# A change to a kernel

A Trainium2 kernel in Tile. Each change is traced through the code before it is run; then its result is given, and at the end why.

## The inputs

From the reference program:

~~~python
D_MODEL = 2048
BATCH = 1
SEQ = 512
DEPTH = 1
N_META = 16
EPS = 1e-6
D_MIX = D_MODEL
GLA_WIDTH = D_MIX // 4
GLA_HEADS = 4
GLA_DV = GLA_WIDTH // GLA_HEADS
GLA_DK = GLA_DV // 2
GLA_RANK = 16
GLA_TAU = 16.0
GLA_CHUNK = 64
DIFF_WIDTH = D_MIX // 4
DIFF_HEADS = 4
DIFF_DV = DIFF_WIDTH // DIFF_HEADS
DIFF_DQK = DIFF_DV // 2
Q_BLOCK = 128
N_BUCKETS = 32
MAX_DISTANCE = 128
SSD_WIDTH = D_MIX // 2
SSD_HEADDIM = 64
SSD_HEADS = SSD_WIDTH // SSD_HEADDIM
SSD_GROUPS = 2
SSD_STATE = 128
SSD_CONV = 5
SSD_CHUNK = 128
SSD_CONV_DIM = SSD_WIDTH + 2 * SSD_GROUPS * SSD_STATE
IN_SIZES = (
    GLA_HEADS * GLA_DK, GLA_HEADS * GLA_DK, GLA_WIDTH, GLA_WIDTH, 2 * GLA_RANK,
    2 * DIFF_HEADS * DIFF_DQK, 2 * DIFF_HEADS * DIFF_DQK, DIFF_WIDTH, DIFF_WIDTH,
    SSD_WIDTH, SSD_CONV_DIM, 2 * SSD_HEADS,
)
IN_TOTAL = sum(IN_SIZES)
kernel_name = 'hybrid_gla_diffattn_ssd_encoder'
_first_inputs = setup_inputs
_narrow_inputs = setup_inputs
~~~

The reference program's inputs, by name, type and shape:

~~~text
x: float32 [1, 512, 2048]
meta_tokens: float32 [16, 2048]
rel_bias: float32 [32, 4]
final_norm_w: float32 [2048]
norm_w: float32 [1, 2048]
w_in: float32 [1, 2048, 6208]
w_out: float32 [1, 2048, 2048]
gla_wa2: float32 [1, 2, 16, 256]
gla_ba: float32 [1, 2, 256]
gla_norm_w: float32 [1, 128]
diff_lambda: float32 [1, 4, 64]
diff_norm_w: float32 [1, 128]
conv_w: float32 [1, 5, 1536]
conv_b: float32 [1, 1536]
ssd_A_log: float32 [1, 2, 16]
ssd_dt_bias: float32 [1, 2, 16]
ssd_D: float32 [1, 16]
ssd_norm_w: float32 [1, 1024]
~~~

## The kernel

This version passes the check below.

~~~python
from contextlib import ExitStack
import math
import concourse.bass as bass
import concourse.tile as tile
from concourse import mybir
from concourse._compat import with_exitstack
F32 = mybir.dt.float32
F32R = mybir.dt.float32r
U32 = mybir.dt.uint32
AF = mybir.ActivationFunctionType
ALU = mybir.AluOpType
AX = mybir.AxisListType
PSUM = bass.MemoryType.PSUM
DRAM = bass.MemoryType.DRAM
P = 128
NM = 16
S = 512
L = NM + S
HA = NM + 2 * P
HB = L - HA
HL = L // 2
D = 2048
KT = D // P
EPS = 1e-6
NC = 4
C_GQ, C_GK, C_GV, C_GG, C_CODE = 0, 256, 512, 1024, 1536
C_DQ, C_DK, C_DV, C_DG = 1568, 2080, 2592, 3104
C_Z, C_X, C_B, C_C, C_DT = 3616, 4640, 5664, 5920, 6176
NTAB = 1040
LAMBDA_INIT = 0.8 - 0.6 * math.exp(-0.3 * 0)
M_ID, M_LE, M_GE, M_ONE, M_DU, M_GT, M_LT, M_LEC, M_GEC = range(9)
def mm(nc, out, lhsT, rhs, start=True, stop=True):
    nc.tensor.matmul(out, lhsT=lhsT, rhs=rhs, start=start, stop=stop)
@with_exitstack
def encoder_kernel(ctx, tc, x, meta, rel_bias, final_norm_w, norm_w, w_in, w_out, gla_wa2, gla_ba,
                   gla_norm_w, diff_lambda, diff_norm_w, conv_w, conv_b, A_log, dt_bias, ssd_D,
                   ssd_norm_w, masks, umask, onehot, pick, out):
    nc = tc.nc
    ctx.enter_context(nc.allow_low_precision(reason="operands split exactly into two float32r parts"))
    ctx.enter_context(nc.allow_non_contiguous_dma(reason="small parameter rows"))
    const = ctx.enter_context(tc.tile_pool(name="const", bufs=1))
    upool = ctx.enter_context(tc.tile_pool(name="upool", bufs=1))
    wpool = ctx.enter_context(tc.tile_pool(name="wpool", bufs=2))
    wk = ctx.enter_context(tc.tile_pool(name="wk", bufs=1))
    small = ctx.enter_context(tc.tile_pool(name="small", bufs=4))
    dram = ctx.enter_context(tc.tile_pool(name="dram", bufs=1, space=DRAM))
    ps_m = ctx.enter_context(tc.tile_pool(name="ps_m", bufs=4, space=PSUM))
    ps_b = ctx.enter_context(tc.tile_pool(name="ps_b", bufs=4, space=PSUM))
    def pm():
        return ps_m.tile([P, 512], F32, name="pm", tag="pm")
    def pb():
        return ps_b.tile([P, 512], F32, name="pb", tag="pb")
    BUFS = {"ya": 12, "o": 8, "st": 12, "ev": 4, "w": 8}
    def slot(tag, shape=None, dt=F32, name=None):
        return wk.tile(shape or [P, 532], dt, name=name or tag, tag=tag, bufs=BUFS[tag])
    def cpy(out, in_, **kw):
        nc.scalar.activation(out, in_, AF.Copy, **kw)
    tt = nc.vector.tensor_tensor
    ts_ = nc.vector.tensor_scalar
    stt = nc.vector.scalar_tensor_tensor
    gtt = nc.gpsimd.tensor_tensor
    xv = x.rearrange("b (t p) d -> (b t) p d", p=P)
    xt = {}
    def load_x(t):
        for j in range(4):
            xt[t, j] = slot("ya" if t < 2 else "o", [P, 512], name="xt")
            nc.sync.dma_start(xt[t, j], xv[t][:, j * 512:(j + 1) * 512])
    warm = const.tile([P, 1], F32, name="warm")
    nc.vector.memset(warm, 0.0)
    nc.scalar.activation(warm, warm, AF.Exp)
    for i in range(2):
        mt = wpool.tile([P, 1024], F32, name="mt", tag="whi" if i else "wlo")
        nc.sync.dma_start(mt[0:NM], meta[:, i * 1024:(i + 1) * 1024])
        for j in range(2):
            xt[4, 2 * i + j] = mt[:, j * 512:(j + 1) * 512]
    load_x(0)
    mtile = const.tile([P, 5, P], F32, name="masks")
    nc.sync.dma_start(mtile[:, M_ID], masks[M_ID])
    ident = mtile[:, M_ID, :]
    load_x(1)
    vecs = slot("st", [92, P], name="vecs")
    nc.sync.dma_start(vecs[0:16], norm_w.rearrange("o (k p) -> (o k) p", p=P))
    nc.sync.dma_start(vecs[16:76], conv_w.rearrange("o k (j p) -> (o k j) p", p=P))
    nc.sync.dma_start(vecs[76:88], conv_b.rearrange("o (j p) -> (o j) p", p=P))
    nc.sync.dma_start(vecs[88:92].rearrange("h (z k) -> h z k", z=2),
                        gla_ba.rearrange("o z (h k) -> (o h) z k", h=4))
    mhalf = const.tile([P, 8], F32, name="mhalf")
    nc.gpsimd.memset(mhalf, -0.5)
    def rstd(ss, n, cols, rows=P):
        v = small.tile([P, 8], F32, name="rs_v", tag="rs_v")
        r = small.tile([P, 8], F32, name="rs_r", tag="rs_r")
        ts_(v[0:rows, 0:cols], ss, 1.0 / n, EPS, ALU.mult, ALU.add)
        gtt(r[0:rows, 0:cols], v[0:rows, 0:cols], mhalf[0:rows, 0:cols], ALU.pow)
        return r
    def wtile(shape, dt, name, tag):
        if tag is None:
            return wpool.tile(shape, dt, name=name, tag=name)
        return slot(tag, shape, dt, name=name)
    def wsplit(parts, shape, raw_tag=None, tag=None):
        raw = wtile(shape, F32, "wraw", raw_tag)
        for dst, src in parts(raw):
            nc.sync.dma_start(dst, src)
        hi = wtile(shape, F32R, "whi", tag)
        lo = wtile(shape, F32R, "wlo", tag)
        with tc.high_priority():
            cpy(hi, raw)
            tt(lo, raw, hi.bitcast(F32), ALU.subtract)
        return hi, lo
    win = w_in.rearrange("o (k p) c -> p (o k) c", p=P)
    wout = w_out.rearrange("o (k p) c -> p (o k) c", p=P)
    def t1_weights(c0, nk, tag):
        out_ = []
        for k0 in range(0, KT, 8):
            raw = wpool.tile([P, 8, P], F32, name="wraw")
            nc.sync.dma_start(raw, win[:, k0:k0 + 8, c0:c0 + P])
            for i in range(0, 8, nk):
                hi = slot(tag, [P, nk, P], F32R, name="whi")
                lo = slot(tag, [P, nk, P], F32R, name="wlo")
                cpy(hi, raw[:, i:i + nk])
                tt(lo, raw[:, i:i + nk], hi.bitcast(F32), ALU.subtract)
                out_.append((hi, lo))
        return out_
    def t1_half(acc, ws, hf):
        nk = KT // len(ws)
        o, us = (acc[0][:, 0:HA], slice(0, HA)) if hf == 0 else (acc[1][:, 0:HB], slice(HA, L))
        for k in range(KT):
            hi, lo = ws[k // nk]
            for n, (wt, ur) in enumerate(((hi, uh[k]), (hi, ul[k]), (lo, uh[k]))):
                mm(nc, o, wt[:, k % nk, :], ur[:, us], k == 0 and n == 0, k == KT - 1 and n == 2)
    def t1(cols, tokens=True):
        acc = (pm(), pm()) if tokens else (pm(),)
        for kc in range(2):
            ks = slice(kc * 8, kc * 8 + 8)
            c0 = cols[0][0]
            hi, lo = wsplit(lambda raw: [(raw, win[:, ks, c0:c0 + P])], [P, 8, P])
            for kk in range(8):
                k = kc * 8 + kk
                for n, (wt, ur) in enumerate(((hi, uh[k]), (hi, ul[k]), (lo, uh[k]))):
                    first = k == 0 and n == 0
                    last = k == KT - 1 and n == 2
                    if tokens:
                        mm(nc, acc[0][:, 0:HA], wt[:, kk, :], ur[:, 0:HA], first, last)
                        mm(nc, acc[1][:, 0:HB], wt[:, kk, :], ur[:, HA:L], first, last)
                    else:
                        mm(nc, acc[0], wt[:, kk, :], ur[:, NM:L], first, last)
        return acc if tokens else acc[0]
    def take(dst, acc, rows=slice(0, P), **kw):
        cpy(dst[rows, 0:HA], acc[0][rows, 0:HA], **kw)
        cpy(dst[rows, HA:L], acc[1][rows, 0:HB], **kw)
    def t2(src, c0, ah, al, off, order=tuple(range(KT)), nk=2):
        acc = [pm() for _ in range(NC)]
        for n in range(0, KT, nk):
            k0 = order[n]
            hi, lo = wsplit(lambda raw: [(raw, src[:, k0:k0 + nk, c0:c0 + 512])], [P, nk, 512])
            for t in range(NC):
                ts = slice(off + t * P, off + (t + 1) * P)
                for kk in range(nk):
                    k = k0 + kk
                    first = n == 0 and kk == 0
                    last = n == KT - nk and kk == nk - 1
                    mm(nc, acc[t], ah[k][:, ts], hi[:, kk, :], first, False)
                    mm(nc, acc[t], ah[k][:, ts], lo[:, kk, :], False, False)
                    mm(nc, acc[t], al[k][:, ts], hi[:, kk, :], False, last)
        return acc
    def v4(ap):
        return ap.rearrange("p (a b) -> p a b", a=4)
    uh = [upool.tile([P, L], F32R, name=f"uh{k}", tag=f"uh{k}") for k in range(KT)]
    ul = [upool.tile([P, L], F32R, name=f"ul{k}", tag=f"ul{k}") for k in range(KT)]
    b_w = t1_weights(C_B, 4, "st")
    comb_w = []
    for k0 in (0, 8):
        raw = slot("ev", [P, 8, 64], name="wraw")
        for i, c0 in enumerate((C_CODE, C_DT)):
            nc.sync.dma_start(raw[:, :, 32 * i:32 * i + 32], win[:, k0:k0 + 8, c0:c0 + 32])
        w_ = wpool.tile([P, 8, P], F32R, name="whi")
        cpy(w_[:, :, 0:64], raw)
        tt(w_[:, :, 64:P], raw, w_[:, :, 0:64].bitcast(F32), ALU.subtract)
        comb_w.append(w_)
    load_x(2)
    load_x(3)
    def comb_half(acc, hf):
        o, us = (acc[0][:, 0:HA], slice(0, HA)) if hf == 0 else (acc[1][:, 0:HB], slice(HA, L))
        for k in range(KT):
            for n, ur in enumerate((uh[k], ul[k])):
                mm(nc, o, comb_w[k // 8][:, k % 8, :], ur[:, us], k == 0 and n == 0, k == KT - 1 and n == 1)
    vt = const.tile([P, 92], F32, name="vt")
    pv = pb()
    nc.tensor.transpose(pv[:, 0:92], vecs, ident[0:92, 0:92])
    nc.vector.tensor_copy(vt, pv[:, 0:92])
    nw = vt[:, 0:16]
    gba = vt[:, 88:92]
    def normalize(t):
        rows = NM if t == 4 else P
        ss = small.tile([P, 1], F32, name="ss")
        ssq = small.tile([P, 5], F32, name="ssq", bufs=5)
        nc.gpsimd.memset(ssq[:, 4:5], EPS)
        for j in range(4):
            scr = slot("w")
            if j < (2 if t < 2 else 3):
                nc.scalar.activation(scr[0:rows, 0:512], xt[t, j][0:rows], AF.Square, scale=D ** -0.5,
                                     accum_out=ssq[0:rows, j:j + 1])
            else:
                nc.vector.tensor_tensor_reduce(scr[0:rows, 0:512], xt[t, j][0:rows], xt[t, j][0:rows], 1.0 / D, 0.0,
                                               ALU.mult, ALU.add, ssq[0:rows, j:j + 1])
        nc.vector.tensor_reduce(ss[0:rows], ssq[0:rows], AX.X, ALU.add)
        r = small.tile([P, 1], F32, name="r")
        gtt(r[0:rows], ss[0:rows], mhalf[0:rows, 0:1], ALU.pow)
        for j in range(4):
            if j == 3:
                cpy(xt[t, j][0:rows], xt[t, j][0:rows], scale=r[0:rows, 0:1])
            else:
                ts_(xt[t, j][0:rows], xt[t, j][0:rows], r[0:rows, 0:1], None, ALU.mult)
    def features(parts, us):
        for k in range(KT):
            pt = pb()
            n = 0
            for t in parts:
                rows = NM if t == 4 else P
                nc.tensor.transpose(pt[:, n:n + rows], xt[t, k // 4][0:rows, (k % 4) * P:(k % 4 + 1) * P],
                                    ident[0:rows, 0:rows])
                n += rows
            cpy(uh[k][:, us], pt[:, 0:n], scale=nw[:, k:k + 1])
            stt(ul[k][:, us], pt[:, 0:n], nw[:, k:k + 1], uh[k][:, us].bitcast(F32), ALU.mult, ALU.subtract)
    for t in (4, 0, 1):
        normalize(t)
    features((4, 0, 1), slice(0, HA))
    comb_ps, b_ps = (pm(), pm()), (pm(), pm())
    t1_half(b_ps, b_w, 0)
    comb_half(comb_ps, 0)
    for t in (2, 3):
        normalize(t)
    features((2, 3), slice(HA, L))
    t1_half(b_ps, b_w, 1)
    comb_half(comb_ps, 1)
    ut = const.tile([P, P], U32, name="umask")
    nc.sync.dma_start(ut, umask)
    row32 = const.tile([P, 80], F32, name="row32")
    nc.sync.dma_start(row32[:, 0:32], dt_bias.rearrange("o z h -> o (z h)").broadcast_to([P, 32]))
    nc.sync.dma_start(row32[:, 32:64], A_log.rearrange("o z h -> o (z h)").broadcast_to([P, 32]))
    nc.sync.dma_start(row32[:, 64:80], ssd_D.broadcast_to([P, 16]))
    gn = const.tile([P, 2, P], F32, name="gn")
    nc.sync.dma_start(gn[:, 0], gla_norm_w.broadcast_to([P, P]))
    nc.sync.dma_start(gn[:, 1], diff_norm_w.broadcast_to([P, P]))
    ts_(gn[:, 0], gn[:, 0], 0.5, None, ALU.mult)
    ts_(gn[:, 1], gn[:, 1], 1.0 - LAMBDA_INIT, 0.5, ALU.mult, ALU.mult)
    nc.sync.dma_start(mtile[:, 1:5], masks[1:5].rearrange("m p q -> p m q"))
    mstr = slot("w", [P, 4, P], name="mstr")
    nc.sync.dma_start(mstr, masks[5:9].rearrange("m p q -> p m q"))
    pks = slot("w", [P, 32], name="pks")
    nc.sync.dma_start(pks, pick.rearrange("p z h -> p (z h)"))
    pkr = const.tile([P, 32], F32R, name="pkr")
    cpy(pkr, pks)
    cwx = const.tile([P, 5, 8], F32, name="cwx")
    cwb = const.tile([P, 5, 4], F32, name="cwb")
    cvv = vt[:, 16:76].rearrange("p (k j) -> p k j", j=12)
    cbb = const.tile([P, 12], F32, name="cbb")
    ts_(cwx, cvv[:, :, 0:8], 0.25, None, ALU.mult)
    ts_(cwb, cvv[:, :, 8:12], 0.5, None, ALU.mult)
    ts_(cbb[:, 0:8], vt[:, 76:84], 0.25, None, ALU.mult)
    ts_(cbb[:, 8:12], vt[:, 84:88], 0.5, None, ALU.mult)
    comb = const.tile([P, L], F32, name="comb")
    for acc, us, n in ((comb_ps[0], slice(0, HA), HA), (comb_ps[1], slice(HA, L), HB)):
        cpy(comb[0:64, us], acc[64:P, 0:n])
        tt(comb[0:64, us], acc[0:64, 0:n], comb[0:64, us], ALU.add)
    ptd = pb()
    for c in range(NC):
        nc.tensor.transpose(ptd[:, c * P:c * P + 64], comb[0:64, NM + c * P:NM + (c + 1) * P], ident[0:64, 0:64])
    ptm = pb()
    nc.tensor.transpose(ptm[0:NM, 0:64], comb[0:64, 0:NM], ident[0:64, 0:64])
    dts = slot("w", [P, 3, 5, 32], name="dts")
    dtx, sp_e, sp_u = dts[:, 0], dts[:, 1], dts[:, 2]
    nc.gpsimd.memset(dtx, 0.0)
    tt(dtx[:, 0:4], v4(ptd)[:, :, 32:64], row32[:, None, 0:32].broadcast_to([P, 4, 32]), ALU.add)
    tt(dtx[0:NM, 4], ptm[0:NM, 32:64], row32[0:NM, 0:32], ALU.add)
    sp_l = slot("w", [P, 5, 32], name="sp_l")
    dtt = const.tile([P, 5, 32], F32, name="dtt")
    nc.scalar.activation(sp_e, dtx, AF.Abs)
    nc.scalar.activation(sp_e, sp_e, AF.Exp, scale=-1.0)
    ts_(sp_u, sp_e, 1.0, None, ALU.add)
    nc.scalar.activation(sp_l, sp_u, AF.Ln)
    stt(sp_e, sp_u, -1.0, sp_e, ALU.add, ALU.subtract)
    nc.scalar.activation(sp_u, sp_l, AF.Exp, scale=-1.0)
    tt(sp_e, sp_e, sp_u, ALU.mult)
    tt(sp_l, sp_l, sp_e, ALU.subtract)
    stt(dtt, dtx, 0.0, sp_l, ALU.max, ALU.add)
    ea = const.tile([P, 32], F32, name="ea")
    nc.scalar.activation(ea, row32[:, 32:64], AF.Exp)
    at = const.tile([P, 5, 32], F32, name="at")
    stt(at, dtt, -1.0, ea[:, None, :].broadcast_to([P, 5, 32]), ALU.mult, ALU.mult)
    pd = pb()
    for j, (m, z) in enumerate(((M_GT, 0), (M_LE, 0), (M_LT, 1), (M_GE, 1), (M_ONE, 0), (M_ONE, 1))):
        mm(nc, pd[:, j * 64:(j + 1) * 64], mstr[:, m - M_GT] if m >= M_GT else mtile[:, m, :],
           at[:, 0:4, z * 16:z * 16 + 16])
    mm(nc, pd[0:NM, 384:400], mstr[0:NM, 0, 0:NM], at[0:NM, 4, 0:16])
    dec = const.tile([P, 6, 4, 16], F32, name="dec")
    nc.scalar.activation(dec.rearrange("p a b c -> p (a b c)"), pd[:, 0:384], AF.Exp)
    Xs = const.tile([P, 2, 4, 16], F32, name="Xs")
    px = pb()
    for z in range(2):
        mm(nc, px[:, z * 64:(z + 1) * 64], mstr[:, 2 + z], at[:, 0:4, z * 16:z * 16 + 16])
    ts_(Xs[:, 0].rearrange("p c h -> p (c h)"), px[:, 0:64], -1.0, None, ALU.mult)
    nc.vector.tensor_copy(Xs[:, 1].rearrange("p c h -> p (c h)"), px[:, 64:128])
    Xr = slot("w", [P, S], F32R, name="Xr")
    for z in range(2):
        px = pb()
        for c in range(NC):
            mm(nc, px[0:32, c * P:(c + 1) * P], at[:, c, :], mstr[:, 2 + z])
        zs = slice(32 * z, 32 * z + 32)
        cpy(Xr[zs], px[0:32])
        tt(Xr[64 + 32 * z:96 + 32 * z], px[0:32], Xr[zs].bitcast(F32), ALU.subtract)
    xem = const.tile([NM, 16], F32, name="xem")
    nc.scalar.activation(xem, pd[0:NM, 384:400], AF.Exp)
    tt(xem, xem, dtt[0:NM, 4, 0:16], ALU.mult)
    xef = const.tile([P, 2, 4, 16], F32, name="xef")
    tt(xef[:, 0], dtt[:, 0:4, 0:16], dec[:, 0], ALU.mult)
    tt(xef[:, 1], dtt[:, 0:4, 16:32], dec[:, 2], ALU.mult)
    dtd = const.tile([P, 4, 16], F32, name="dtd")
    tt(dtd, dtt[:, 0:4, 0:16], dtt[:, 0:4, 16:32], ALU.subtract)
    def conv_tile(j, tag, cps=None):
        if cps is None:
            cps = t1([(C_X + j * P, P, 0)])
        xp = slot("ev", name="xp")
        nc.gpsimd.memset(xp[:, 0:2], 0.0)
        nc.gpsimd.memset(xp[:, 530:532], 0.0)
        take(xp[:, 2:530], cps)
        cw = cwx[:, :, j] if j < 8 else cwb[:, :, j - 8]
        acc = slot(tag, [P, L], name="acc")
        ts_(acc, xp[:, 0:L], cw[:, 0:1], cbb[:, j:j + 1], ALU.mult, ALU.add)
        for k in range(1, 5):
            stt(acc, xp[:, k:k + L], cw[:, k:k + 1], acc, ALU.mult, ALU.add)
        th = slot("ev", [P, L], name="th")
        nc.scalar.activation(th, acc, AF.Tanh, scale=2.0 if j < 8 else 1.0)
        stt(acc, th, 1.0, acc, ALU.add, ALU.mult)
        return acc
    def hb(ap):
        return ap[:, :, None].broadcast_to([ap.shape[0], ap.shape[1], 64])
    def h3(ap):
        return ap.rearrange("p (h d) -> p h d", d=64)
    def bc(ap):
        return ap[:, :, None].broadcast_to([P, 4, P])
    scd = const.tile([P, 2, NC], F32, name="scd")
    dfac = const.tile([P, NC, 16], F32, name="dfac")
    yacc = {}
    def ssd_decay(g):
        em = []
        for h in range(g * 8, g * 8 + 8):
            dtm = slot("w", [P, 4, P], name="dtm")
            gtt(dtm, mtile[:, None, M_LE, :].broadcast_to([P, 4, P]), bc(dtd[:, :, h]), ALU.mult)
            gtt(dtm, dtm, bc(dtt[:, 0:4, 16 + h]), ALU.add)
            sg = slot("w", [P, 4, P], name="sg")
            for z in range(2):
                px = pb()
                mm(nc, px, pkr[:, z * 16 + h:z * 16 + h + 1].broadcast_to([P, P]), Xr)
                for c in range(NC):
                    if z == 0:
                        nc.scalar.activation(sg[:, c], px[:, c * P:(c + 1) * P], AF.Identity, bias=Xs[:, 0, c, h:h + 1])
                    else:
                        stt(sg[:, c], px[:, c * P:(c + 1) * P], Xs[:, 1, c, h:h + 1], sg[:, c], ALU.subtract, ALU.min)
            m = slot("ya", [P, 4, P], name="m")
            nc.scalar.activation(m, sg, AF.Exp)
            tt(m, m, dtm, ALU.mult)
            em.append(m)
        return em
    def halves(src, hi, lo):
        cpy(hi, src)
        tt(lo, src, hi.bitcast(F32), ALU.subtract)
    def mm3(out, a, b):
        mm(nc, out, a[0], b[0], True, False)
        mm(nc, out, a[0], b[1], False, False)
        mm(nc, out, a[1], b[0], False, True)
    def ssd_group(g, em):
        BT = conv_tile(8 + g, "st", b_ps if g == 0 else None)
        CT = conv_tile(10 + g, "st")
        xfs = [conv_tile(4 * g + j, "o") for j in range(4)]
        G8 = slice(g * 8, g * 8 + 8)
        G8b = slice(16 + g * 8, 24 + g * 8)
        def cs(c):
            return slice(0, NM) if c == 4 else slice(NM + c * P, NM + (c + 1) * P)
        Bt = [slot("st", [P, 4, P], F32R, name="Bt") for _ in range(2)]
        pt = pb()
        for c in range(NC):
            nc.tensor.transpose(pt[:, c * P:(c + 1) * P], BT[:, cs(c)], ident)
        halves(v4(pt), *Bt)
        CTs = [slot("st", [P, L], F32R, name="CTs") for _ in range(2)]
        halves(CT, *CTs)
        Btm = small.tile([NM, P], F32, name="Btm", bufs=2)
        pt = pb()
        nc.tensor.transpose(pt[0:NM, 0:P], BT[:, 0:NM], ident)
        nc.vector.tensor_copy(Btm, pt[0:NM, 0:P])
        sc = slot("st", [P, 4, P], name="sc")
        pt = pb()
        for c in range(NC):
            mm(nc, pt[:, c * P:(c + 1) * P], BT[:, cs(c)], CT[:, cs(c)])
        cpy(sc, v4(pt))
        for c in range(NC):
            junk = small.tile([P, P], F32, name="junk", bufs=2)
            nc.vector.tensor_tensor_reduce(junk, sc[:, c], ident, 1.0, 0.0, ALU.mult, ALU.add, scd[:, g, c:c + 1])
            stt(dfac[:, c, G8], dtt[:, c, G8b], scd[:, g, c:c + 1], row32[:, 64 + g * 8:72 + g * 8],
                ALU.mult, ALU.add)
        xk = {}
        for c in (4, 0, 1, 2, 3):
            rows = NM if c == 4 else P
            pt = pb()
            for j in range(4):
                nc.tensor.transpose(pt[0:rows, j * P:(j + 1) * P], xfs[j][:, cs(c)], ident)
            xk[c] = slot("st", [P, 512], name="xk")
            cpy(xk[c][0:rows], pt[0:rows])
        for c in range(NC):
            py = pb()
            for i, m in enumerate(em):
                if c == 0:
                    tt(m, m, sc, ALU.mult)
                for hh in (slice(0, 64), slice(64, P)):
                    mm(nc, py[hh, i * 64:(i + 1) * 64], m[:, c, hh], xk[c][:, i * 64:(i + 1) * 64])
            ys = slot("o" if g else "ya", [P, 512], name="ya")
            yacc[g, c] = ys
            gtt(h3(ys), h3(xk[c]), hb(dfac[:, c, G8]), ALU.mult)
            tt(ys, py, ys, ALU.add)
        def state(z, c, S0):
            rows = NM if c == 4 else P
            xe = slot("w", [P, 512], name="xe")
            fac = xem[:, G8] if c == 4 else xef[:, z, c, G8]
            gtt(h3(xe[0:rows]), h3(xk[c][0:rows]), hb(fac), ALU.mult)
            p_ = pb()
            if c == 4:
                mm(nc, p_, Btm, xe[0:rows])
            else:
                xs = [slot("w", [P, 512], F32R, name="xs") for _ in range(2)]
                halves(xe, *xs)
                mm3(p_, [b_[:, c] for b_ in Bt], xs)
            Sn = slot("w", [P, 512], name="Sn")
            if S0 is None:
                cpy(Sn, p_)
            else:
                gtt(h3(Sn), h3(S0), hb(dec[:, 4 + z, c, G8]), ALU.mult)
                tt(Sn, p_, Sn, ALU.add)
            return Sn
        def yoff(z, c, S0):
            p_ = pb()
            Ss = [slot("w", [P, 512], F32R, name="Ss") for _ in range(2)]
            halves(S0, *Ss)
            mm3(p_, [c_[:, cs(c)] for c_ in CTs], Ss)
            t_ = slot("w", [P, 512], name="yo")
            tt(h3(t_), h3(p_), hb(dec[:, 1 + 2 * z, c, G8]), ALU.mult)
            gtt(yacc[g, c], yacc[g, c], t_, ALU.add)
        Sf = state(0, 4, None)
        Sb = state(1, 3, None)
        for i in range(4):
            yoff(0, i, Sf)
            if i < 3:
                Sf = state(0, i, Sf)
                yoff(1, 2 - i, Sb)
            if i < 2:
                Sb = state(1, 2 - i, Sb)
    for g in range(2):
        ssd_group(g, ssd_decay(g))
    def tok(acc, tag, cuts, name):
        vf = slot("ev", [P, L], name="vf")
        take(vf, acc)
        main, rest = cuts
        pt = pb()
        for c in range(4):
            nc.tensor.transpose(pt[:, c * P:(c + 1) * P], vf[:, main + c * P:main + (c + 1) * P], ident)
        v = slot(tag, [P, 4, P], name=name)
        nc.vector.tensor_copy(v, v4(pt))
        pt = pb()
        nc.tensor.transpose(pt[0:NM, 0:P], vf[:, rest:rest + NM], ident)
        vm = small.tile([NM, P], F32, name=name + "m", bufs=4 if name == "vd" else 2)
        nc.vector.tensor_copy(vm, pt[0:NM, 0:P])
        return v, vm
    wa = const.tile([32, 4, P], F32, name="wa")
    nc.gpsimd.memset(wa, 0.0)
    for z in range(2):
        nc.gpsimd.dma_start(wa[16 * z:16 * z + 16, :, 64 * z:64 * z + 64],
                            gla_wa2[:, z].rearrange("o r (h k) -> (o r) h k", h=4))
    F, B = slice(0, 64), slice(64, 128)
    og = [slot("o", [P, 512], name="og") for _ in range(NC)]
    def flat(tl):
        return tl.rearrange("p c t -> p (c t)")
    def decays(h, reset):
        t_ = slot("w", [P, L], name="gt")
        G = slot("w", [P, L], name="G")
        for hf in range(2):
            hs = slice(hf * HL, (hf + 1) * HL)
            pg = pb()
            mm(nc, pg[:, 0:HL], wa[:, h, :], comb[0:32, hs])
            nc.scalar.activation(t_[:, hs], pg[:, 0:HL], AF.Abs, bias=gba[:, h:h + 1])
            ts_(G[:, hs], pg[:, 0:HL], gba[:, h:h + 1], 0.0, ALU.add, ALU.min)
        nc.scalar.activation(t_, t_, AF.Exp, scale=-1.0)
        nc.scalar.activation(t_, t_, AF.Ln, bias=1.0)
        X = slot("w", [P, L], name="X")
        tt(G, G, t_, ALU.subtract)
        nc.vector.tensor_tensor_scan(X, reset, G, 0.0, ALU.mult, ALU.add)
        Xx = v4(X[:, NM:L])
        tot = small.tile([P, 4], F32, name="tot", tag="tot")
        mid = small.tile([P, 4], F32, name="mid", tag="mid")
        sin = small.tile([P, 4], F32, name="sin", tag="sin")
        gdec = small.tile([P, 4], F32, name="gdec", tag="gdec")
        zr = small.tile([P, 4], F32, name="zr", tag="zr")
        nc.vector.tensor_copy(tot, Xx[:, :, 127])
        nc.vector.tensor_copy(mid[F], Xx[F, :, 63])
        ts_(mid[B], Xx[B, :, 63], -1.0, None, ALU.mult)
        tt(X[B], G[B], X[B], ALU.subtract)
        nc.vector.tensor_copy(sin[F], mid[F])
        tt(sin[B], mid[B], tot[B], ALU.add)
        nc.scalar.activation(sin, sin, AF.Exp, scale=1.0 / 16)
        nc.scalar.activation(gdec, tot, AF.Exp, scale=1.0 / 16)
        nc.vector.tensor_copy(zr[F], tot[F])
        nc.gpsimd.memset(zr[B], 0.0)
        E = [slot("st", [P, 4, P], name=f"E{i}") for i in range(3)]
        tt(E[0], Xx, bc(mid), ALU.subtract)
        tt(E[2], bc(zr), Xx, ALU.subtract)
        nc.scalar.activation(E[1], E[0], AF.Exp, scale=-1.0 / 16)
        nc.scalar.activation(E[0], E[0], AF.Exp, scale=1.0 / 16)
        nc.scalar.activation(E[2], E[2], AF.Exp, scale=1.0 / 16)
        Em = small.tile([64, NM], F32, name="Em", tag="Em")
        tt(Em, X[F, NM - 1:NM].broadcast_to([64, NM]), X[F, 0:NM], ALU.subtract)
        nc.scalar.activation(Em, Em, AF.Exp, scale=1.0 / 16)
        return E, Em, sin, gdec
    def gla_decays(p):
        reset = slot("w", [P, L], name="reset")
        nc.gpsimd.memset(reset, 1.0)
        nc.gpsimd.memset(reset[:, 0:1], 0.0)
        for c in range(NC):
            nc.gpsimd.memset(reset[:, NM + c * P:NM + c * P + 1], 0.0)
        return [decays(2 * p + i, reset) for i in range(2)]
    def gla_pair(p, dd):
        kps = t1([(C_GK + p * P, P, 0)])
        kf = slot("ev", [P, L], name="kf")
        take(kf, kps)
        qps = t1([(C_GQ + p * P, P, 0)], tokens=False)
        qf = slot("ev", [P, S], name="qf")
        cpy(qf, qps, scale=0.125)
        kout = []
        for i in range(2):
            E, Em, sin, gdec = dd[i]
            hr = slice(64 * i, 64 * i + 64)
            kd = slot("w", [P, L], name="kd")
            for z in (F, B):
                cpy(kd[z], kf[hr])
            tt(flat(E[1]), flat(E[1]), kd[:, NM:L], ALU.mult)
            tt(flat(E[2]), flat(E[2]), kd[:, NM:L], ALU.mult)
            tt(Em, Em, kd[F, 0:NM], ALU.mult)
            pt = pb()
            for c in range(4):
                nc.tensor.transpose(pt[:, c * P:(c + 1) * P], E[2][:, c], ident)
            ko = slot("w", [P, 4, P], name="ko")
            cpy(ko, v4(pt))
            pt = pb()
            nc.tensor.transpose(pt[0:NM, 0:64], Em, ident[0:64, 0:64])
            km = small.tile([NM, 64], F32, name="km", bufs=2)
            nc.vector.tensor_copy(km, pt[0:NM, 0:64])
            kout.append((ko, km))
        for i in range(2):
            E = dd[i][0]
            qd = slot("w", [P, S], name="qd")
            for z in (F, B):
                cpy(qd[z], qf[64 * i:64 * i + 64])
            tt(flat(E[0]), flat(E[0]), qd, ALU.mult)
        after = gla_decays(1) if p == 0 else None
        for i in range(2):
            h = 2 * p + i
            E, Em, sin, gdec = dd[i]
            ko, km = kout[i]
            v, vm = tok(t1([(C_GV + h * P, P, 0)]), "ya", (NM, 0), "gv")
            Sp = slot("w", [P, 4, P], name="Sp")
            nc.gpsimd.memset(Sp[B, 3], 0.0)
            pt = pb()
            mm(nc, pt[0:64, 0:P], km, vm)
            nc.vector.tensor_copy(Sp[F, 0], pt[0:64, 0:P])
            pc = pb()
            for c in range(4):
                mm(nc, pc[:, c * P:(c + 1) * P], ko[:, c], v[:, c])
            for c in range(3):
                stt(Sp[F, c + 1], Sp[F, c], gdec[F, c:c + 1], pc[F, c * P:(c + 1) * P], ALU.mult, ALU.add)
            for c in (3, 2, 1):
                stt(Sp[B, c - 1], Sp[B, c], gdec[B, c:c + 1], pc[B, c * P:(c + 1) * P], ALU.mult, ALU.add)
            tt(Sp, Sp, bc(sin), ALU.mult)
            pf_, pk_ = pb(), pb()
            H0, H1 = slice(0, 64), slice(64, 128)
            for c in range(4):
                pf, pk = pf_[:, c * P:(c + 1) * P], pk_[:, c * P:(c + 1) * P]
                mm(nc, pf[:, H1], E[1][F, c], E[0][F, c, H1])
                mm(nc, pk[H0, H0], E[1][B, c, H0], E[0][B, c, H0])
                mm(nc, pk[H1, H1], E[1][B, c, H1], E[0][B, c, H1])
                mm(nc, pf[H0, H0], E[1][F, c, H0], E[0][F, c, H0])
                mm(nc, pf[H1, H0], E[1][B, c, H1], E[0][B, c, H0])
            A = slot("w", [P, 4, P], name="A")
            tt(A, v4(pf_), mtile[:, None, M_DU, :].broadcast_to([P, 4, P]), ALU.mult)
            for hh in (H0, H1):
                nc.vector.copy_predicated(A[hh, :, hh], ut[hh, None, hh].broadcast_to([64, 4, 64]),
                                          v4(pk_[hh])[:, :, hh])
            po = pb()
            for c in range(4):
                mm(nc, po[:, c * P:(c + 1) * P], A[:, c], v[:, c], True, False)
                mm(nc, po[:, c * P:(c + 1) * P], E[0][:, c], Sp[:, c], False, True)
            ss = small.tile([P, 4], F32, name="ssd4")
            for c in range(4):
                junk = small.tile([P, P], F32, name="junk", bufs=2)
                nc.scalar.activation(junk, po[:, c * P:(c + 1) * P], AF.Square, accum_out=ss[:, c:c + 1])
            r = rstd(ss, P, 4)
            for c in range(4):
                ts_(og[c][:, h * P:(h + 1) * P], po[:, c * P:(c + 1) * P], r[:, c:c + 1], None, ALU.mult)
        return after
    dd = gla_decays(0)
    def silu2(g):
        th = slot("ev", [P, 512], name="th")
        nc.scalar.activation(th, g, AF.Tanh, scale=0.5)
        stt(th, th, 1.0, g, ALU.add, ALU.mult)
        return th
    for g in range(2):
        snw = slot("st", [P, 512], name="snw")
        nc.gpsimd.dma_start(snw, ssd_norm_w[:, g * 512:(g + 1) * 512].broadcast_to([P, 512]))
        acc = t2(win, C_Z + g * 512, uh, ul, NM)
        for c in range(NC):
            s_ = silu2(acc[c])
            y = yacc[g, c]
            tt(y, y, s_, ALU.mult)
            ss = small.tile([P, 1], F32, name="ss")
            nc.scalar.activation(s_, y, AF.Square, accum_out=ss)
            r = rstd(ss, 512, 1)
            stt(y, y, r[:, 0:1], snw, ALU.mult, ALU.mult)
    gla_pair(1, gla_pair(0, dd))
    rb = const.tile([32, 4], F32, name="rb")
    nc.gpsimd.dma_start(rb, rel_bias)
    tabd = dram.tile([4, NTAB], F32, name="tabd")
    for i in range(0, NTAB, 512):
        n = min(512, NTAB - i)
        oh = slot("w", [32, 512], name="oh")
        nc.gpsimd.dma_start(oh[:, 0:n], onehot[:, i:i + n])
        p_ = pb()
        mm(nc, p_[0:4, 0:n], rb, oh[:, 0:n])
        tb = slot("w", [4, 512], name="tb")
        nc.vector.tensor_copy(tb[:, 0:n], p_[0:4, 0:n])
        nc.gpsimd.dma_start(tabd[:, i:i + n], tb[:, 0:n])
    tabr = dram.tile([4, P, NTAB], F32, name="tabr")
    for h in range(4):
        nc.gpsimd.dma_start(tabr[h], tabd[h:h + 1, :].broadcast_to([P, NTAB]))
    lp = slot("w", [P, 4, 64], name="lp")
    nc.gpsimd.dma_start(lp.rearrange("p a b -> p (a b)"),
                        diff_lambda.rearrange("o a b -> o (a b)").broadcast_to([P, 256]))
    ls = const.tile([P, 4], F32, name="ls")
    for i in range(2):
        tt(lp[:, 2 * i], lp[:, 2 * i], lp[:, 2 * i + 1], ALU.mult)
        nc.vector.tensor_reduce(ls[:, i:i + 1], lp[:, 2 * i], AX.X, ALU.add)
    nc.scalar.activation(ls[:, 0:2], ls[:, 0:2], AF.Exp)
    stt(ls[:, 2:3], ls[:, 1:2], -LAMBDA_INIT, ls[:, 0:1], ALU.add, ALU.subtract)
    nlam = ls[:, 2:3]
    vd = [tok(t1([(C_DV + h * P, P, 0)]), "ya", (0, 512), "vd") for h in range(4)]
    od = [slot("ya", [P, 512], name="od") for _ in range(NC)]
    def attention(h):
        bt = wk.tile([P, 912], F32, name="bt", tag="bt", bufs=1)
        r0 = tabr[h, 0:1, 0:1]
        nc.gpsimd.dma_start(bt, bass.AP(tensor=r0.tensor, offset=r0.offset + 127, ap=[[NTAB - 1, P], [1, 912]]))
        kps = t1([(C_DK + h * P, P, 0)])
        kh = [slot("st", [P, L], F32R, name="kh") for _ in range(2)]
        kl = [slot("st", [P, L], F32R, name="kl") for _ in range(2)]
        AB = [(slice(64 * i, 64 * i + 64), slice(64 - 64 * i, 128 - 64 * i)) for i in range(2)]
        for i, (a, b) in enumerate(AB):
            for ps, us, n in ((kps[0], slice(0, HA), HA), (kps[1], slice(HA, L), HB)):
                for r_ in (a, b):
                    cpy(kh[i][r_, us], ps[a, 0:n])
                    tt(kl[i][r_, us], ps[a, 0:n], kh[i][a, us].bitcast(F32), ALU.subtract)
        qps = t1([(C_DQ + h * P, P, 0)], tokens=False)
        qs = [slot("st", [P, S], F32R, name="qs") for _ in range(2)]
        for i, (a, b) in enumerate(AB):
            cpy(qs[i][a], qps[a], scale=0.125)
            stt(qs[i][b], qps[a], 0.125, qs[i][a].bitcast(F32), ALU.mult, ALU.subtract)
        return bt, kh, kl, qs
    def softmax(h, b, src):
        bt, kh, kl, qs = src
        bs = slice(b * P, (b + 1) * P)
        sm = small.tile([P, 8], F32, name="sm")
        pr = []
        for i in range(2):
            p = slot("w", [P, L], name="p")
            for hf in range(2):
                hs = slice(hf * HL, (hf + 1) * HL)
                ps = pb()
                mm(nc, ps[:, 0:HL], qs[i][:, bs], kh[i][:, hs], True, False)
                mm(nc, ps[:, 0:HL], qs[i][:, bs], kl[i][:, hs], False, True)
                b0 = P * (3 - b) + hf * HL
                nc.vector.tensor_tensor_reduce(p[:, hs], ps[:, 0:HL], bt[:, b0:b0 + HL], 1.0, -3.0e38,
                                               ALU.add, ALU.max, sm[:, 2 * hf + i:2 * hf + i + 1])
            pr.append(p)
        tt(sm[:, 4:6], sm[:, 0:2], sm[:, 2:4], ALU.max)
        ts_(sm[:, 4:6], sm[:, 4:6], -1.0, None, ALU.mult)
        for i in range(2):
            nc.scalar.activation(pr[i], pr[i], AF.Exp, bias=sm[:, 4 + i:5 + i], accum_out=sm[:, 6 + i:7 + i])
        rr = small.tile([P, 4], F32, name="rr")
        nc.vector.reciprocal(rr[:, 0:2], sm[:, 6:8])
        stt(rr[:, 2:3], rr[:, 1:2], nlam, sm[:, 6:7], ALU.mult, ALU.mult)
        stt(pr[0], pr[1], rr[:, 2:3], pr[0], ALU.mult, ALU.add)
        return pr[0], rr
    def values(h, b, w_, rr):
        v, vm = vd[h]
        pt = pb()
        for c in range(4):
            nc.tensor.transpose(pt[:, c * P:(c + 1) * P], w_[:, c * P:(c + 1) * P], ident)
        wT = slot("w", [P, 512], name="wT")
        cpy(wT, pt)
        po = pb()
        nc.tensor.transpose(po[0:NM, 128:256], w_[:, 512:528], ident)
        wT2 = small.tile([NM, P], F32, name="wT2", bufs=2)
        nc.vector.tensor_copy(wT2, po[0:NM, 128:256])
        for c in range(4):
            mm(nc, po[:, 0:P], wT[:, c * P:(c + 1) * P], v[:, c], c == 0, False)
        mm(nc, po[:, 0:P], wT2, vm, False, True)
        junk = small.tile([P, P], F32, name="junk", bufs=2)
        ss = small.tile([P, 1], F32, name="ss")
        nc.scalar.activation(junk, po[:, 0:P], AF.Square, scale=rr[:, 0:1], accum_out=ss)
        r = rstd(ss, P, 1)
        ts_(od[b][:, h * P:(h + 1) * P], po[:, 0:P], r[:, 0:1], rr[:, 0:1], ALU.mult, ALU.mult)
    pend = None
    for h in range(4):
        src = attention(h)
        for b in range(NC):
            w_, rr = softmax(h, b, src)
            if pend:
                values(*pend)
            pend = (h, b, w_, rr)
    values(*pend)
    for o_, i, col in ((og, 0, C_GG), (od, 1, C_DG)):
        for c in range(NC):
            gtt(v4(o_[c]), v4(o_[c]), gn[:, i][:, None, :].broadcast_to([P, 4, P]), ALU.mult)
        acc = t2(win, col, uh, ul, NM)
        for c in range(NC):
            s_ = silu2(acc[c])
            tt(o_[c], o_[c], s_, ALU.mult)
    korder = tuple(range(8, 16)) + tuple(range(0, 4)) + tuple(range(4, 8))
    mh, ml = [None] * KT, [None] * KT
    for k in korder:
        pt = pb()
        for c in range(NC):
            src, j = (og[c], k) if k < 4 else ((od[c], k - 4) if k < 8 else (yacc[(k - 8) // 4, c], k % 4))
            nc.tensor.transpose(pt[:, c * P:(c + 1) * P], src[:, j * P:(j + 1) * P], ident)
        mh[k] = upool.tile([P, S], F32R, name=f"mh{k}", tag=f"uh{k}")
        ml[k] = upool.tile([P, S], F32R, name=f"ml{k}", tag=f"ul{k}")
        cpy(mh[k], pt)
        tt(ml[k], pt, mh[k].bitcast(F32), ALU.subtract)
    hx, fw = {}, []
    for b in range(4):
        f = slot("st", [P, 512], name="fw")
        nc.scalar.dma_start(f, final_norm_w.rearrange("(o d) -> o d", o=1)[:, b * 512:(b + 1) * 512].broadcast_to([P, 512]))
        fw.append(f)
        for t in range(NC):
            hx[t, b] = slot("ya" if b < 2 else "o", [P, 512], name="hx")
            nc.scalar.dma_start(hx[t, b], xv[t][:, b * 512:(b + 1) * 512])
    hss = const.tile([P, 4, 5], F32, name="hss")
    nc.gpsimd.memset(hss[:, :, 3], EPS)
    ov = out.rearrange("(t p) d -> t p d", p=P)
    def residual(t, b, acc):
        tt(hx[t, b], acc, hx[t, b], ALU.add)
        junk = slot("ev", [P, 512], name="junk")
        nc.scalar.activation(junk, hx[t, b], AF.Square, scale=D ** -0.5, accum_out=hss[:, t, b:b + 1])
    def out_products(o, t, k, hi, lo, first, last):
        ts = slice(t * P, (t + 1) * P)
        mm(nc, o, mh[k][:, ts], hi, first, False)
        mm(nc, o, mh[k][:, ts], lo, False, False)
        mm(nc, o, ml[k][:, ts], hi, False, last)
    for b in range(3):
        acc = t2(wout, b * 512, mh, ml, 0, korder)
        for t in range(NC):
            residual(t, b, acc[t])
        for t in range(NC):
            gtt(hx[t, b], hx[t, b], fw[b], ALU.mult)
    acc = [pm() for _ in range(NC)]
    kept = []
    nc.vector.tensor_reduce(hss[:, :, 4], hss[:, :, 0:4], AX.X, ALU.add)
    for n in range(0, KT, 2):
        k0 = korder[n]
        if n in (8, 10):
            ws = [(k, *wsplit(lambda raw: [(raw, wout[:, k:k + 1, 1536:2048])], [P, 1, 512], None, "w"))
                  for k in (k0, k0 + 1)]
            ws = [(k, hi[:, 0, :], lo[:, 0, :]) for k, hi, lo in ws]
        else:
            hi, lo = wsplit(lambda raw: [(raw, wout[:, k0:k0 + 2, 1536:2048])], [P, 2, 512])
            ws = [(k0 + i, hi[:, i, :], lo[:, i, :]) for i in range(2)]
        if n >= 8:
            kept += ws
            continue
        for t in range(NC):
            for k, hi, lo in ws:
                out_products(acc[t], t, k, hi, lo, k == korder[0], False)
    for t in range(NC):
        for k, hi, lo in kept:
            out_products(acc[t], t, k, hi, lo, False, k == korder[-1])
        with tc.high_priority():
            tt(hx[t, 3], acc[t], hx[t, 3], ALU.add)
            junk = slot("ev", [P, 512], name="junk")
            ss = small.tile([P, 1], F32, name="ss")
            nc.vector.tensor_tensor_reduce(junk, hx[t, 3], hx[t, 3], 1.0 / D, hss[:, t, 4:5], ALU.mult, ALU.add, ss)
            r = small.tile([P, 1], F32, name="r")
            gtt(r, ss, mhalf[:, 0:1], ALU.pow)
            cpy(hx[t, 0], hx[t, 0], scale=r[:, 0:1])
            cpy(hx[t, 1], hx[t, 1], scale=r[:, 0:1])
            ts_(hx[t, 2], hx[t, 2], r[:, 0:1], None, ALU.mult)
            stt(hx[t, 3], hx[t, 3], r[:, 0:1], fw[3], ALU.mult, ALU.mult)
            for b in (2, 0, 3, 1):
                nc.sync.dma_start(ov[t][:, b * 512:(b + 1) * 512], hx[t, b])
_INS = ['x', 'meta_tokens', 'rel_bias', 'final_norm_w', 'norm_w', 'w_in', 'w_out', 'gla_wa2', 'gla_ba',
        'gla_norm_w', 'diff_lambda', 'diff_norm_w', 'conv_w', 'conv_b', 'ssd_A_log', 'ssd_dt_bias',
        'ssd_D', 'ssd_norm_w']
def _consts():
    import numpy as np
    i = np.arange(P)
    r, c = i[:, None], i[None, :]
    masks = np.stack([r == c, r <= c, r >= c, r + c >= 0, r + c >= 0, r > c, r < c,
                      (r <= c) * 1.0 - (r < 64), (r >= c) * 1.0 - (r >= 64)]).astype(np.float32)
    masks[M_DU] = 1.0 + np.eye(P, dtype=np.float32)
    umask = (r > c).astype(np.uint32)
    rel = np.arange(NTAB) - (S + NM - 1)
    n = np.abs(rel)
    nf = np.maximum(n, 1).astype(np.float32)
    large = 8 + (np.log(nf / np.float32(8)) / np.float32(math.log(16.0)) * np.float32(8)).astype(np.int32)
    large = np.minimum(large, 15)
    bucket = np.where(rel > 0, 16, 0) + np.where(n < 8, n, large)
    onehot = (np.arange(32)[:, None] == bucket[None, :]).astype(np.float32)
    pick = np.zeros((P, 2, 16), np.float32)
    for z in range(2):
        for h in range(16):
            pick[48 * z + h, z, h] = pick[64 + 48 * z + h, z, h] = 1.0
    return {'masks': masks, 'umask': umask, 'onehot': onehot, 'pick': pick}
def build(arrays):
    import concourse.bacc as bacc
    nc = bacc.Bacc("TRN2", target_bir_lowering=False, num_devices=1)
    args = [nc.dram_tensor(k, v.shape, mybir.dt.from_np(v.dtype), kind="ExternalInput").ap()
            for k, v in arrays.items()]
    args.append(nc.dram_tensor("out_0_dram", (S, D), F32, kind="ExternalOutput").ap())
    with tile.TileContext(nc, schedule_with_timeline_sim=True) as tc:
        encoder_kernel(tc, *args)
    return nc
def kernel(**inputs):
    import numpy as np
    from concourse.bass_utils import run_bass_kernel_spmd
    arrays = {f"in_{k}_dram": np.ascontiguousarray(inputs[k]) for k in _INS}
    arrays.update({f"in_{k}_dram": v for k, v in _consts().items()})
    nc = build(arrays)
    r = run_bass_kernel_spmd(nc, [arrays], core_ids=[0])
    return r.results[0]["out_0_dram"].reshape(1, S, D)
~~~

## The check

Each version is built for the chip and then run in the instruction-level simulator with its race detector on. The run must end, and the outputs must be finite and agree with the reference within bounds. A version can fail by a data race, a semaphore race, a deadlock, NaN or inf, wrong values, a read of memory that it has not written, or a refusal by the build. The simulator fills memory that was never written with NaN and refuses most reads of bytes that still belong to an earlier tile. Tile gives a tile its slot at its first write; tiles of one tag take their slots in the order in which the code first writes them, while other ready work may be reordered; a deadlock over slots is found when the kernel is built. The race detector takes semaphore waits and drains, with what follows from them, as order. Queue order serves between TensorE's matmuls and transposes, except in the row-tile case below; on another engine it does not order a compute instruction's write after an earlier compute instruction's read, whatever the distance. It also counts as data races, when nothing orders them, two engines on one PSUM bank and 32-partition quadrant, reads included; two matmuls from different row tiles of one tiling mode into one bank and quadrant; and two Pool instructions in which different Q7 cores both read or both write the same 16 partitions, the cores being counted from each operand's start partition. A wait on an engine's compute instruction covers its earlier compute instructions. Most reads of SBUF or PSUM bytes last written under another tensor's name are refused, padding included.

## Change 1, to the kernel above

~~~diff
--- before.py
+++ after.py
@@ -580,11 +580,9 @@
             H0, H1 = slice(0, 64), slice(64, 128)
             for c in range(4):
                 pf, pk = pf_[:, c * P:(c + 1) * P], pk_[:, c * P:(c + 1) * P]
-                mm(nc, pf[:, H1], E[1][F, c], E[0][F, c, H1])
-                mm(nc, pk[H0, H0], E[1][B, c, H0], E[0][B, c, H0])
-                mm(nc, pk[H1, H1], E[1][B, c, H1], E[0][B, c, H1])
-                mm(nc, pf[H0, H0], E[1][F, c, H0], E[0][F, c, H0])
-                mm(nc, pf[H1, H0], E[1][B, c, H1], E[0][B, c, H0])
+                for out_, z, m, n in ((pf, F, H0, H1), (pf, F, H1, H1), (pk, B, H0, H0), (pf, B, H1, H0),
+                                      (pf, F, H0, H0), (pk, B, H1, H1)):
+                    mm(nc, out_[m, n], E[1][z, c, m], E[0][z, c, n])
             A = slot("w", [P, 4, P], name="A")
             tt(A, v4(pf_), mtile[:, None, M_DU, :].broadcast_to([P, 4, P]), ALU.mult)
             for hh in (H0, H1):
~~~

### Trace

1. The single hunk is in `gla_pair`, inside `for c in range(4)`. Five matmuls into the PSUM tiles `pf_` and `pk_` (tag "pb") become six. `pf[:, H1]` is split by output partition into `pf[H0, H1]` and `pf[H1, H1]`, and the issue order changes. No tile, tag or semaphore is added.

2. Values. `F` is partitions 0-63 and `B` is 64-127 of `E[0]` and `E[1]`. The new list, with `mm(out_[m, n], E[1][z, c, m], E[0][z, c, n])`:
- a: `pf[H0,H1]`, F
- b: `pf[H1,H1]`, F
- c: `pk[H0,H0]`, B
- d: `pf[H1,H0]`, B
- e: `pf[H0,H0]`, F
- f: `pk[H1,H1]`, B

The old `pf[:, H1]` with lhsT `E[1][F, c]` (128 columns) equals a plus b, since lhsT columns become output partitions. Matmuls c, f, e and d match the four other old lines operand for operand.

3. Coverage. The four blocks of `pf` (a, b, d, e) cover all 128×128 elements of each chunk, so `tt(A, v4(pf_), ...)` reads only written bytes. `copy_predicated` reads `pk_[hh][:, :, hh]`, which c and f write. Each matmul has `start=True, stop=True`, so clearing written-bits does not disturb any accumulation. For c=0 the columns are 0-127, and for c=3 they are 384-511, inside one 512-column bank.

4. Operand legality. Every matmul is now K=64, M=64, N=64. Operands start at partition 0 or 64, and outputs start at 0 or 64. The Trainium skill, "TensorE: Matmul & The Clock Gate", says the row tile follows the operands' start partition and the column tile follows the output's start partition, at 0/32/64/96. All six satisfy that.

5. Bank rule. Do two different row tiles now write one bank and quadrant? The Trainium skill, "PSUM — Partial Sum Buffer", states that different row tiles may not access one bank at once and that software must order them. The check counts two matmuls from different row tiles of one tiling mode into one bank and quadrant as a race. It also excludes row tiles from queue order.

6. Old code, bank `pf_`:
- `pf[:, H1]`: row tile 0, K=64, M=128, quadrants 0-3.
- `pf[H0,H0]`: row tile 0, 64×64 mode, quadrants 0-1.
- `pf[H1,H0]`: row tile 64, 64×64 mode, quadrants 2-3.

Within the 64×64 mode, the two row tiles sat on disjoint quadrants. The only F write into quadrants 2-3 was the M=128 matmul, which has a different tile shape. The wide first matmul therefore kept the old code outside the counted rule.

7. New code, bank `pf_`, trip c=0:
- a: row 0, quadrants 0-1, columns 64-127.
- b: row 0, quadrants 2-3, columns 64-127.
- d: row 64, quadrants 2-3, columns 0-63.
- e: row 0, quadrants 0-1, columns 0-63.

Matmuls b and d are both 64×64 mode, come from row tiles 0 and 64, and write the same tile's bank on quadrants 2-3. Disjoint columns do not help, because the rule is per bank and quadrant.

8. Does anything order b before d? Only c lies between them. It writes `pk_`, and its inputs `E[1]` and `E[0]` are the same tiles that a and b have already waited on. On the first trip c may wait for the slot of `pk_`, but that wait is on the slot's earlier reader and not on b's completion. Tile gives two TensorE writes into one tile only queue order, and the code has no drain or extra dependency here. The pair stays unordered for the detector.

9. Later trips repeat the pair. At c=1, b writes columns 192-255 and d writes columns 128-191 of the same bank. That b also follows d of c=0 from the other row tile. At c=3, b writes 448-511 and d writes 384-447. By then both slots are held and no wait remains between the matmuls. A scheduler reordering of ready matmuls does not separate the pair either.

10. Bank `pk_`: c and f both come from row tile 64 and write quadrants 0-1 and 2-3, so there is no cross-row pair. The readers of both banks depend on the writers through Tile's tracking, as `A` is computed from `pf_`. Slot use is still `pf_, pk_ = pb(), pb()`, so no new deadlock over slots arises.

11. Weighing. Values, coverage, legality and slots all close. One fault remains, and it is present on every schedule: b and d write `pf_` on quadrants 2-3 from different row tiles of one tiling mode with no semaphore between them. The race detector should report it in the first head of `gla_pair(0, dd)`, before any output comparison. The forecast is a data race through a PSUM bank conflict.

Verdict before the run: it fails with a data race (chance of passing: 6 in 100).

### Result

The version failed with a data race.

~~~text
PsumBankConflict: PSUM bank conflict (core 0): PE WRITE(pb_4166) and the earlier PE WRITE(pb_4166) both use PSUM bank 6, partitions 64-95, and nothing orders them: the earlier instruction is PE instruction #2319 and engine PE is only synchronized with PE instructions through #2278. PSUM collision: two Tensor Engine matmuls from different row tiles (stationary operands at SBUF partitions 0 and 64, tiling mode 64x64) write the same PSUM bank quadrant (partitions 64-127 and 64-127) without ordering. The PE array runs different row tiles of one tiling mode concurrently; on trn2 this is NRT error 1004 (PSUM_COLLISION) at 4 or more fp32 columns per matmul and silently wrong sums at 1-2 columns.
Prior Instruction I-4169 :  PE Matmult out=[dt.float32@pb_4166_set+32832:[[512, 64], [1, 64]]] in=[dt.float32@E0_3086_set+64:[[512, 64], [1, 64]], dt.float32@E1_3087_set+64:[[512, 64], [1, 64]]] start_tensor_calc=True stop_tensor_calc=True tile_size=(64, 64) tile_position=(0, 64) 
Current Instruction I-4171 :  PE Matmult out=[dt.float32@pb_4166_set+32768:[[512, 64], [1, 64]]] in=[dt.float32@E0_3086_set+32768:[[512, 64], [1, 64]], dt.float32@E1_3087_set+32832:[[512, 64], [1, 64]]] start_tensor_calc=True stop_tensor_calc=True tile_size=(64, 64) tile_position=(64, 64) 
~~~

## Trying a fix

Step 8 found it: I-4169 is b (`pf[H1,H1]`, stationary partition 0) and I-4171 is d (`pf[H1,H0]`, stationary partition 64), both 64x64 into `pb_4166`, bank 6. Giving d to `pk` leaves one row tile per bank and keeps all six products; `A` must then read d there.

~~~diff
--- before.py
+++ after.py
@@ -581,9 +581,11 @@
             for c in range(4):
                 pf, pk = pf_[:, c * P:(c + 1) * P], pk_[:, c * P:(c + 1) * P]
-                for out_, z, m, n in ((pf, F, H0, H1), (pf, F, H1, H1), (pk, B, H0, H0), (pf, B, H1, H0),
+                for out_, z, m, n in ((pf, F, H0, H1), (pf, F, H1, H1), (pk, B, H0, H0), (pk, B, H1, H0),
                                       (pf, F, H0, H0), (pk, B, H1, H1)):
                     mm(nc, out_[m, n], E[1][z, c, m], E[0][z, c, n])
             A = slot("w", [P, 4, P], name="A")
-            tt(A, v4(pf_), mtile[:, None, M_DU, :].broadcast_to([P, 4, P]), ALU.mult)
+            tt(A[H0], v4(pf_[H0]), mtile[H0, None, M_DU, :].broadcast_to([64, 4, P]), ALU.mult)
+            tt(A[H1, :, H1], v4(pf_[H1])[:, :, H1], mtile[H1, None, M_DU, H1].broadcast_to([64, 4, 64]), ALU.mult)
+            nc.vector.tensor_copy(A[H1, :, H0], v4(pk_[H1])[:, :, H0])
             for hh in (H0, H1):
                 nc.vector.copy_predicated(A[hh, :, hh], ut[hh, None, hh].broadcast_to([64, 4, 64]),
~~~

All `F` products now write `pf_` and all `B` products write `pk_`, so neither bank sees two row tiles. Reads of `pf_` skip its unwritten lower-left blocks. `M_DU` is one off the diagonal, so the plain copy keeps the values, and the three writes cover `A` before the predicated copies. No slot is added. The remaining risk is a partial-tile view or a hidden fault elsewhere; both look small beside the closed race. Chance of passing: 91 in 100.

The patched version passed the check.

The patched version passed, so the partial views built and no second fault showed; it was not run on a chip. The patch cures the fault: `pf_` takes only `F` products and `pk_` only `B` products, with no order added by hand. All six 64×64 matmuls of the change stay. Given up are d's place in `pf` and the single multiply into `A`, now two multiplies and a copy.

## Why change 1 failed

The check's rule decides: two row tiles of one tiling mode must not write one bank quadrant unordered, whatever the columns. The Trainium skill, "PSUM — Partial Sum Buffer", agrees. Before the change `pf[H1, H0]` was already a row-64 write; the only row-0 write into partitions 64-127 had 128 stationary columns, another tiling mode. A chip would be harmed too: that page reports error 1004 at four or more fp32 columns (not run on a chip).

The trace in hindsight. Step 7 decided it and holds. Step 6 inferred that the 128-column matmul falls under another tiling mode; the message's "row tiles of one tiling mode" supports that. Step 8 rested on no wait standing between the two writes, and the message settles it. The message does not name the head, so step 11's first head of `gla_pair(0, dd)` stays likely. The trace named no second fault, and the patched version showed none.

To carry over. When a matmul into PSUM is split, reshaped or moved, list for each bank and quadrant the operand start partition and tile size of every matmul that writes it. Two row tiles of one tiling mode on the same quadrant of one bank need separate banks, separate quadrants, a wait or an explicit drain, even with disjoint columns.
